# A change to a kernel

A Trainium2 kernel in raw Bass. Each change is traced through the code before it is run; then its result is given, and at the end why.

## The inputs

From the reference program:

~~~python
D_MODEL = 1024
BATCH = 1
SEQ = 256
DEPTH = 1
FOX_HEADS = 8
FOX_HEAD_DIM = 64
FOX_WIDTH = FOX_HEADS * FOX_HEAD_DIM
RET_HEADS = 4
RET_HEAD_DIM = 128
RET_WIDTH = RET_HEADS * RET_HEAD_DIM
MIX_WIDTH = FOX_WIDTH + RET_WIDTH
D_FF = 4 * D_MODEL
Q_BLOCK = 128
RET_CHUNK = 128
ROPE_BASE = 10000.0
EPS = 1e-6
N_MOD = 6
IN_COLS = 4 * FOX_WIDTH + FOX_HEADS + 4 * RET_WIDTH
DEPTH_2 = 2
NSA_HEADS = 8
NSA_KV_GROUPS = 2
NSA_HPG = NSA_HEADS // NSA_KV_GROUPS
NSA_HEAD_DIM = 64
NSA_WIDTH = NSA_HEADS * NSA_HEAD_DIM
NSA_KV_WIDTH = NSA_KV_GROUPS * NSA_HEAD_DIM
NSA_N_KV = 6
CMP_BLOCK = 32
CMP_STRIDE = 16
SEL_BLOCK = 64
SEL_TOP_N = 16
WINDOW = 512
NSA_QBLOCK = 64
POOL_WINDOWS = (2, 4, 8, 16)
POOL_GROUPS = len(POOL_WINDOWS)
POOL_WIDTH = D_MODEL - NSA_WIDTH
POOL_GROUP_DIM = POOL_WIDTH // POOL_GROUPS
A_IN = NSA_WIDTH + NSA_N_KV * NSA_KV_WIDTH + 3 * NSA_HEADS + POOL_WIDTH
GLA_HEADS = 4
GLA_KEY_WIDTH = D_MODEL // 2
GLA_VAL_WIDTH = D_MODEL
GLA_GATE_RANK = 16
def setup_inputs(seed=0):
    out = dict(first_inputs(seed))
    for name, value in second_inputs(seed + 1).items():
        if name != "x":
            out[name + "_2"] = value
    return out
def setup_inputs(seed=0):
    import zlib
    import numpy as np
    out = dict(_drawn_inputs(seed))
    spreads = {}
    factors = {'q_norm_gain': 8.0,
     'k_norm_gain': 8.0,
     'fox_out_gain': 8.0,
     'ret_out_gain': 7.239,
     'a_cmp_pos_2': 7.672,
     'a_cmp_b1_2': 54.69,
     'c_gate_b_2': 5.543}
    for name, (base, spread) in spreads.items():
        noise = np.random.default_rng([zlib.crc32(name.encode()), seed]).standard_normal(out[name].shape)
        drawn = base * np.exp(spread * noise) if base else spread * noise
        out[name] = __import__('jax').numpy.asarray(drawn.astype(out[name].dtype))
    for name, factor in factors.items():
        out[name] = (out[name] * factor).astype(out[name].dtype)
    return out
~~~

## The kernel

This version passes the check below. Parts that the changes do not touch are left out, as marked.

~~~python
from contextlib import ExitStack
import concourse.bass as bass
from concourse import mybir
F32 = mybir.dt.float32
F32R = mybir.dt.float32r
BF16 = mybir.dt.bfloat16
ACT = mybir.ActivationFunctionType
ALU = mybir.AluOpType
AX = mybir.AxisListType.X
P = 128
D = 1024
S = 256
NT = S // P
KC = D // P
# ... lines 15 to 23 left out
BLK = 4
KPT = 2
FFB = 256
MLP_STEPS = FF // FFB
MLP_TILES = 4 * MLP_STEPS
# ... lines 29 to 32 left out
A_IN = [(512, 512), (0, 512), (1024, 280), (1304, 512)]
# ... lines 34 to 38 left out
T_AIN = T_MLP0 + MLP_TILES
T_AOUT = T_AIN + BLK * len(A_IN)
# ... lines 41 to 73 left out
def units(n):
    return 4 * (n - 1) - (4 if n > 4 else 0)
# ... lines 76 to 85 left out
NCMP = 15
HC = 8 * NCMP
# ... lines 88 to 112 left out
    decay = np.zeros((P, 4, S), np.float64)
# ... lines 114 to 118 left out
    bands = np.zeros((P, 4, 384), np.float64)
# ... lines 120 to 130 left out
def block_program(nc, dram, out):
    with ExitStack() as ctx:
        def sb(name, shape, dt=F32):
            return ctx.enter_context(nc.sbuf_tensor(name, shape, dt))
        def sem(name):
            return ctx.enter_context(nc.semaphore(name))
# ... lines 137 to 141 left out
        hT_hi, hT_lo = hT[:, :, 0, :], hT[:, :, 1, :]
        acc = sb("acc", [P, 6 * D])
        rows = sb("rows", [P, 2, D])
        proj = sb("proj", [P, NT, 3072])
        qT = sb("qT", [P, 2 * D])
        kT = sb("kT", [P, 2 * D])
        uhi = sb("uhi", [P, 2, 512], F32R)
        ulo = sb("ulo", [P, 2, 512], F32R)
        sc = sb("sc", [P, 2, 512])
# ... lines 151 to 157 stand in the diff
        identb = sb("identb", [P, P], BF16)
# ... lines 159 to 169 stand in the diff
        bfor = sb("bfor", [P, 8])
        junk = sb("junk", [P, 1])
# ... lines 172 to 174 left out
        bn = sb("bn", [P, NT, 16])
        nhalf = sb("nhalf", [P, 8])
# ... lines 177 to 183 stand in the diff
        dec = sb("dec", [P, 4, 4])
        PJ = ctx.enter_context(nc.psum_tensor("PJ", [P, 4, 512], F32))
        AT = ctx.enter_context(nc.psum_tensor("AT", [P, 4, 512], F32))
        ident = cst[:, C_ID:C_ID + P]
        raw_full = [sem(f"raw_full{i}") for i in range(RAW)]
        hi_done = sem("hi_done")
        raw_done = sem("raw_done")
        w_used = sem("w_used")
        half_done = sem("half_done")
        prod_done = sem("prod_done")
        bank_free = [sem("bank_free0"), sem("bank_free1")]
        ld_c, ld_cst, ld_row, ld_tab, ld_sel, ld_sm = [sem(n) for n in (
# ... lines 196 to 209 left out
        tr_done, hThi_done, hTlo_done = sem("tr_done"), sem("hThi_done"), sem("hTlo_done")
        wsm_hi_done, wsm_done = sem("wsm_hi_done"), sem("wsm_done")
        dseq, aseq = sem("dseq"), sem("aseq")
        gt_sig = sem("gt_sig")
        ffT_mm, ffT_done, ff_mm, ff_abs, ff_ln, ff_done, cum_mm, cum_done = [sem(n) for n in (
            "ffT_mm", "ffT_done", "ff_mm", "ff_abs", "ff_ln", "ff_done", "cum_mm", "cum_done")]
        qk_norm, hd_tr, hd_done = sem("qk_norm"), sem("hd_tr"), sem("hd_done")
        at_mm, at_max, at_exp, at_tr, at_trd, at_pv, at_out = [sem(n) for n in (
            "at_mm", "at_max", "at_exp", "at_tr", "at_trd", "at_pv", "at_out")]
        rope_done, rt_tr, rt_done, rs_mm, rp_done, rv_mm = [sem(n) for n in (
            "rope_done", "rt_tr", "rt_done", "rs_mm", "rp_done", "rv_mm")]
        x_upd = sem("x_upd")
        up_out, uhi_done, ulo_done, usq, up_mm, up_tr = [sem(n) for n in (
# ... lines 223 to 228 stand in the diff
        ct_tr, ct_done, cv_mm, pm_mm, pm_done, py_mm, pl_hi, pl_lo, at_w, on_hi, on_lo = [sem(n) for n in (
            "ct_tr", "ct_done", "cv_mm", "pm_mm", "pm_done", "py_mm", "pl_hi", "pl_lo", "at_w", "on_hi", "on_lo")]
        ld_mix, ld_nsm, ld_nsa, ld_gla = sem("ld_mix"), sem("ld_nsm"), sem("ld_nsa"), sem("ld_gla")
        aT_mm, aT_done, z_mm, z_abs, z_ln, loga_done, b_mm, eb_done, kz_done = [sem(n) for n in (
            "aT_mm", "aT_done", "z_mm", "z_abs", "z_ln", "loga_done", "b_mm", "eb_done",
            "kz_done")]
        g_tr, g_trd, ga_mm, ga_done, up_st, st_done, go_mm = [sem(n) for n in (
            "g_tr", "g_trd", "ga_mm", "ga_done", "up_st", "st_done", "go_mm")]
        stored = sem("stored")
        def bank(pb, t):
            if pb == 2:
                return AT[:, 2 + t, :]
            return PJ[:, 2 * (1 - pb if pb < 2 else pb % 2) + t, :]
        B_IN, B_OUT = 0, 8
        B_MLP0, B_AIN = 10, 12
        B_AOUT, B_MLP1, B_CIN = 16, 18, 20
# ... lines 245 to 247 left out
        RQ, RK = RG, FK
        VCB, PCT, CSB = 1816, 2328, 2584
# ... lines 250 to 258 stand in the diff
        NF = len(GRP)
        up_banks = lambda j: slice(0, 2) if j % 2 else slice(2, 4)
# ... lines 261 to 263 left out
        def rows_of(t):
            return slice(t * P, (t + 1) * P)
# ... lines 266 to 269 left out
        u4 = lambda a: a[:, :, :].rearrange("p a (b s) -> p (a b) s", b=2)
# ... lines 271 to 369 left out
        def _(pool):
# ... lines 371 to 376 left out
            def bcast(dst, src):
                return pool.dma_start(dst, src.unsqueeze(0).broadcast_to([P, src.shape[0]]))
# ... lines 379 to 386 left out
            nc.gpsimd.memset(kT[64:P, :], 0.0).then_inc(acc_zero, 1)
            pool.wait_ge(h0_lo, KC)
            pool.wait_ge(acc_zero, 4)
            nc.gpsimd.memset(qT[64:P, :], 0.0).then_inc(acc_zero, 1)
            pool.wait_ge(acc_zero, 5)
            pool.dma_start(qT[64:72, :], dram["sel_c"]).then_inc(ld_sel, 16)
            pool.dma_start(kT[96:104, :], dram["sel_c"]).then_inc(ld_sel, 16)
            for c in (S_FQ, S_FK):
                rsqrt(c, 8)
                rsqrt(c + 8, 8)
# ... lines 397 to 410 stand in the diff
                bcast(rows[:, 1, :], dram[b][n // 2]).then_inc(ld_row, 16)
            load_ln(0)
            rsqrt(S_N2, 1)
# ... lines 414 to 423 stand in the diff
            pool.dma_start(acc[:, KPOS:KPOS + 32].rearrange("p (i m) -> p i m", i=2),
# ... lines 425 to 430 left out
            pool.wait_ge(pl_lo, 4)
            pool.wait_ge(on_lo, 2)
            bcast(acc[:, GB:GB + 512], dram["c_gate_b_2"][0]).then_inc(ld_gla, 16)
            bcast(acc[:, NG:NG + 256], dram["c_norm_g_2"][0]).then_inc(ld_gla, 16)
# ... lines 435 to 456 left out
        def _(act):
            order = [0]
            def link(ins):
                order[0] += 1
                ins.then_inc(aseq, 1)
                act.wait_ge(aseq, order[0])
# ... lines 463 to 581 left out
            act.dma_start(bfor[:, :], dram["b_forget"].broadcast_to([P, 8])).then_inc(ld_sm, 16)
# ... lines 583 to 590 left out
            act.wait_ge(ld_sm, 64)
            nc.scalar.activation(qkgain[:, 2:3], qkgain[:, 0:1], ACT.Copy, scale=0.125).then_inc(cast_done, 1)
# ... lines 593 to 599 stand in the diff
                nc.scalar.activation(lf[:, 3, :], lf[:, 2, :], ACT.Ln, bias=1.0).then_inc(ff_ln, 1)
            def head_squares(b):
                act.wait_ge(w_used, T_IN + 10 + b)
                for t in range(NT):
                    if b > 0:
                        act.wait_ge(sc_free, 2 * (b - 1) + t + 1)
                    nc.scalar.activation(sc[:, t, :], bank(b, t), ACT.Square).then_inc(sq_done, 1)
            def minus_cum():
                act.wait_ge(cum_mm, 1)
                act.wait_ge(acc_zero, 4)
                nc.scalar.activation(kT[64:72, :].rearrange("r (h s) -> r h s", h=8),
                                     AT[64:72, 1, 0:S].unsqueeze(1).broadcast_to([8, 8, S]), ACT.Copy,
                                     scale=-1.0).then_inc(cum_done, 1)
            def probs_out(n):
                act.wait_ge(at_tr, n + 1)
                if n >= 2:
                    act.wait_ge(at_pv, n - 1)
                nc.scalar.activation(prT[:, n % 2, :], AT[:, 2, :], ACT.Copy).then_inc(at_trd, 1)
            def heads_out(f):
# ... lines 619 to 625 left out
                nc.scalar.activation(dst[:, 4 * j:4 * j + 4, rows_of(t)],
                                     AT[0:64, 2 + f % 2, :].rearrange("d (h s) -> d h s", h=4), ACT.Copy,
                                     scale=gain).then_inc(hd_done, 1)
            def block_out(pb, s_end, col, n=512, scale=1.0):
                act.wait_ge(w_used, s_end)
                for t in range(NT):
                    nc.scalar.activation(proj[:, t, col:col + n], bank(pb, t)[:, 0:n], ACT.Copy, scale=scale)\
                        .then_inc(bank_free[pb % 2], 1)
            def exps(n):
                br, t, heads = GROUPS[n]
                act.wait_ge(at_max, n + 1)
                if n >= 2:
                    act.wait_ge(at_tr, n - 1)
                w = 512 // len(heads)
                for u, h in enumerate(heads):
                    ins = nc.scalar.activation(pr[:, n % 2, u * w:(u + 1) * w], AT[:, S_BANK[n], u * w:(u + 1) * w],
                                               ACT.Exp, bias=nmax[:, n % 2, u:u + 1],
                                               accum_out=rsum[:, t, 8 * br + h:8 * br + h + 1])
                ins.then_inc(at_exp, 1)
# ... lines 645 to 711 left out
            mod_row_out(5)
            hi_to(T_AIN + 1)
# ... lines 714 to 719 stand in the diff
                    nc.scalar.activation(
# ... lines 721 to 727 stand in the diff
                b = AT[0:n, 2 if f == 7 else 2 + f % 2, :]
                nc.scalar.activation(dst, b if len(dst.shape) == 2 else b.rearrange("d (h s) -> d h s", h=4),
# ... lines 730 to 739 stand in the diff
                ins.then_inc(c_z, 1)
            def gelu_exp():
                act.wait_ge(c_e, 1)
                nc.scalar.activation(gel[:, 3, :], gel[:, 2, :], ACT.Exp, scale=-GELU_C).then_inc(c_gel, 1)
            def branch_gates():
                act.wait_ge(bank_free[0], 2 * ((B_AIN + 2) // 2) + 2)
                nc.scalar.activation(proj[:, :, N_GT:N_GT + 24], proj[:, :, N_GT:N_GT + 24], ACT.Exp,
                                     scale=-1.0).then_inc(gate_exp, 1)
            def cmp_exp():
                act.wait_ge(cs_sub, 1)
                nc.scalar.activation(proj[:, 0, CSB:CSB + 240], proj[:, 0, CSB:CSB + 240], ACT.Exp).then_inc(cs_exp, 1)
            def cmp_out():
                act.wait_ge(ct_tr, 1)
                nc.scalar.activation(proj[0:HC, 0, PCT:PCT + S], AT[0:HC, 0, 0:S], ACT.Copy).then_inc(ct_done, 1)
            def u_out():
                act.wait_ge(w_used, T_AIN + 16)
                for t in range(NT):
                    nc.scalar.activation(proj[:, t, N_U:N_U + 512], bank(B_AIN + 3, t), ACT.Copy).then_inc(bank_free[1], 1)
            def means_out():
                for k in range(2):
                    act.wait_ge(pm_mm, k + 1)
                    nc.scalar.activation(proj[:, 1, RT_ + 512 * k:RT_ + 512 * (k + 1)], PJ[:, k, :],
                                         ACT.Copy).then_inc(pm_done, 1)
# ... lines 763 to 769 stand in the diff
                act.wait_ge(cv_mm, 1)
                act.wait_ge(w_used, T_AOUT)
                nc.scalar.activation(hT_hi[:, 0:4, rows_of(t)], AT[:, NSA_O[t], :].rearrange("p (c s) -> p c s", c=4),
                                     ACT.Copy).then_inc(on_hi, 1)
# ... lines 774 to 787 stand in the diff
            tiles(T_AOUT, T_AOUT + 4, {
                0: [lambda: exps(14)], 1: [lambda: exps(15)], 2: [lambda: exps(16)],
# ... lines 790 to 862 left out
        def _(dve):
            order = [0]
            def link(ins):
                order[0] += 1
                ins.then_inc(dseq, 1)
                dve.wait_ge(dseq, order[0])
# ... lines 869 to 1070 left out
            def maxima(n):
                u = len(GROUPS[n][2])
                dve.wait_ge(at_mm, n + 1)
                if n >= 2:
                    dve.wait_ge(at_exp, n - 1)
                nc.vector.tensor_reduce(nmax[:, n % 2, 0:u], AT[:, S_BANK[n], :].rearrange("p (u k) -> p u k", u=u),
                                        AX, ALU.max, negate=True).then_inc(at_max, 1)
            def probs_out(n):
                dve.wait_ge(at_tr, n + 1)
                if n >= 2:
                    dve.wait_ge(at_pv, n - 1)
                nc.vector.tensor_copy(prT[:, n % 2, :], AT[:, 2, :]).then_inc(at_trd, 1)
# ... lines 1083 to 1094 left out
                variance(col, n, width)
            def fox_final(t):
# ... lines 1097 to 1109 stand in the diff
                    cos = cst[:, C_COS + P * t:C_COS + P * (t + 1)].unsqueeze(1).broadcast_to([P, 4, P])
                    sin = cst[:, C_SIN + P * t:C_SIN + P * (t + 1)].unsqueeze(1).broadcast_to([P, 4, P])
# ... lines 1112 to 1116 left out
                    ins.then_inc(bank_free[b % 2], 1)
                    dve.wait_ge(bank_free[b % 2], 2 * (b // 2) + t + 1)
# ... lines 1119 to 1128 stand in the diff
                    variance(S_RO + 4 * t, 4, P)
                dve.wait_ge(hd_tr, 8)
# ... lines 1131 to 1193 left out
            for t in range(NT):
                for h in range(2):
                    add_gated(B_MLP0, t, h, (T_AIN, T_AIN), mod(5)).then_inc(src_ready, 1)
                for j in range(2):
                    quarter_lo(3, 2 * t + j)
# ... lines 1199 to 1205 stand in the diff
                        own = slice(64 * a, 64 * a + 64)
                        src = kT[own, i * 512:(i + 1) * 512].rearrange("d (g c j) -> d j g c", g=2, j=16)
                        dst = acc[own, KB + 480 * i:KB + 480 * (i + 1)].rearrange("d (b m g c) -> d b m g c", b=2, m=8, g=2)
                        for b in range(2):
                            pos = acc[own, KPOS + 16 * i + 8 * b:KPOS + 16 * i + 8 * b + 8]
# ... lines 1211 to 1216 stand in the diff
                link(ts(gel[:, 1, :], gel[:, 1, :], 0.044715, 1.0, ALU.mult, ALU.add))
                tt(gel[:, 2, :], gel[:, 1, :], gel[:, 0, :], ALU.mult).then_inc(c_e, 1)
            def gelu_end():
# ... lines 1220 to 1223 left out
                nc.vector.tensor_copy(proj[0:64, 1, GVR:GVR + HC].rearrange("e (g a c) -> e g a c", g=2, a=4),
                                      gel[:, 5, 30:60].rearrange("e (g c) -> e g c", g=2).unsqueeze(2).broadcast_to(
# ... lines 1226 to 1232 stand in the diff
            gate_of = proj[:, :, N_GT:N_GT + 24].rearrange("p t (h b) -> p t h b", b=3)
            def gates_out():
# ... lines 1235 to 1239 left out
            cs = csf.rearrange("p (t h c) -> p t h c", t=NT, h=8)
            csr = csf.rearrange("p (r c) -> p r c", c=NCMP)
            m01 = cst[:, C_M01:C_M01 + 30].rearrange("p (t c) -> p t c", t=NT).unsqueeze(2).broadcast_to([P, NT, 8, NCMP])
# ... lines 1243 to 1249 stand in the diff
            def cmp_probs():
                dve.wait_ge(cs_exp, 1)
# ... lines 1252 to 1257 left out
                tt(csr, csr, wide(cred[:, 2, :], NCMP), ALU.mult).then_inc(cs_p, 1)
            def weigh(n):
                br, t, heads = GROUPS[n]
                dve.wait_ge(at_exp, n + 1)
                h = slice(8 * br + heads[0], 8 * br + heads[-1] + 1)
                v = rinv[:, t, h]
                link(ts(v, rsum[:, t, h], 1e-30, None, ALU.max))
                link(nc.vector.reciprocal(v, v))
                link(tt(v, v, gate_of[:, t, heads[0]:heads[-1] + 1, 1 + br], ALU.mult))
                p_ = pr[:, n % 2, :].rearrange("p (u k) -> p u k", u=len(heads))
                tt(p_, p_, wide(v, 512 // len(heads)), ALU.mult).then_inc(at_w, 1)
            def nsa_lo(t):
                dve.wait_ge(on_hi, t + 1)
                tt(hT_lo[:, 0:4, rows_of(t)], AT[:, NSA_O[t], :].rearrange("p (c s) -> p c s", c=4),
                   hT_hi[:, 0:4, rows_of(t)].bitcast(F32), ALU.subtract).then_inc(on_lo, 1)
# ... lines 1273 to 1286 stand in the diff
            }, range(12, 15))
            tiles(T_AOUT, T_AOUT + 4, {
# ... lines 1289 to 1399 left out
        def _(pe):
# ... lines 1401 to 1419 left out
            def tile_part(o, s, t, hi, lo, k0, n=512, start=False, stop=False):
                for kk in range(KPT):
                    w = slice(512 * kk, 512 * kk + n)
                    ins = three(o[:, 0:n], hi[:, k0 + kk, rows_of(t)], lo[:, k0 + kk, rows_of(t)], whi[:, s % SPL, w],
                                wlo[:, s % SPL, w], start and kk == 0, stop and kk == KPT - 1)
                return ins
# ... lines 1426 to 1436 left out
            def first_block(pb, s0, stage, turn1):
                for t in range(NT):
# ... lines 1439 to 1443 left out
                    for i in range(BLK):
                        if i % 2 == 0:
                            pe.wait_ge(hTlo_done, units(stage) + 2 * t + i // 2 + 1)
                        if t == 0:
                            pe.wait_ge(raw_done, raw_of(s0 + i) + 1)
# ... lines 1449 to 1461 stand in the diff
                s = s0 + 4 + q
# ... lines 1463 to 1465 left out
                if t == NT - 1:
                    ins.then_inc(w_used, 1)
# ... lines 1468 to 1476 left out
            def small(n, done):
                for k in range(KC):
                    mm(AT[0:2 * n, 0, 0:S], wsm2[:, k, 0:2 * n], hT_hi[:, k, :], start=k == 0, stop=False,
                       skip_group_check=True)
                    ins = mm(AT[0:n, 0, 0:S], wsm2[:, k, 0:n], hT_lo[:, k, :], start=False, stop=k == KC - 1,
                             skip_group_check=True)
# ... lines 1483 to 1490 left out
            def mlp(m, s0, pb, stage, src, early=None, spare=None):
# ... lines 1492 to 1573 left out
                for t in range(NT):
# ... lines 1575 to 1578 left out
                    for j, f, h in parts:
# ... lines 1580 to 1590 left out
                        elif t == NT - 1 and h == 1:
                            ins.then_inc(w_used, 1)
                        elif t == NT - 1 and last:
                            ins.then_inc(half_done, 1)
            def softmax_scores(n):
                br, t, heads = GROUPS[n]
                fox = n < NF
# ... lines 1598 to 1600 left out
                kw = P * (t + 1)
                n_heads = len(heads)
# ... lines 1603 to 1613 stand in the diff
                if n == 0:
                    pe.wait_ge(hd_done, 8)
                if n >= NF:
                    pe.wait_ge(at_w, n - NF + 1)
# ... lines 1618 to 1806 left out
                mod_bcast(5, 2)
            mlp(0, T_MLP0, B_MLP0, 2, from_q, quarters(3, from_x, (0, 1)), gate_f_row)
# ... lines 1809 to 1829 stand in the diff
                    pe.wait_ge(kb_done, i + 1)
                    for m in range(16):
                        ins = mm(AT[0:64, 0, 32 * i:32 * i + 30], acc[:, 1024 * i + 64 * m:1024 * i + 64 * (m + 1)],
                                 acc[:, KB + 480 * i + 30 * m:KB + 480 * i + 30 * (m + 1)], start=m == 0, stop=m == 15)
# ... lines 1834 to 1850 stand in the diff
                for t in range(NT):
                    ins = nc.tensor.transpose(AT[0:HC, 0, t * P:(t + 1) * P], proj[:, 0, CSB + HC * t:CSB + HC * (t + 1)],
# ... lines 1853 to 1858 left out
            def cmp_values():
                pe.wait_ge(ct_done, 1)
                for t in range(NT):
                    for c in range(4):
                        ins = mm(AT[:, NSA_O[t], c * P:(c + 1) * P], proj[0:HC, 0, VCB + c * P:VCB + (c + 1) * P],
                                 proj[0:HC, 0, PCT + t * P:PCT + (t + 1) * P], start=started(t, {0, 1}), stop=False,
                                 skip_group_check=True)
# ... lines 1866 to 1876 stand in the diff
                pe.wait_ge(at_trd, n + 1)
# ... lines 1878 to 1882 left out
                for e in range(2):
# ... lines 1884 to 1887 left out
                    else:
                        for kt in range(NT):
                            ins = mm(o[:, c0:c0 + P], proj[:, kt, v0:v0 + 64],
                                     prT[:, n % 2, (2 * e + kt) * P:(2 * e + kt + 1) * P], start=started(t, {e}),
                                     stop=br == 1 and kt == 1, skip_group_check=True)
                ins.then_inc(at_pv, 1)
# ... lines 1894 to 1905 stand in the diff
                pe.wait_ge(pm_done, 2)
# ... lines 1907 to 1911 left out
            S_, T_, V_ = nsa_scores, nsa_probs, nsa_values
            between = {
                4: [lambda: nsa_transposes(0), lambda: nsa_transposes(1)], 5: [lambda: nsa_transposes(2)],
                7: [compress], 8: [lambda: nsa_transposes(3), lambda: nsa_transposes(4)],
                9: [lambda: nsa_transposes(5), lambda: nsa_transposes(6), compress2],
                10: [lambda: S_(6)],
                11: [lambda: S_(7), lambda: cmp_scores((0,))],
                12: [lambda: T_(6), lambda: S_(8), lambda: cmp_scores((1,))],
                13: [lambda: V_(6), lambda: nsa_transposes(7), lambda: T_(7), lambda: S_(9)],
                14: [lambda: V_(7), cmp_transposes, lambda: T_(8), lambda: S_(10)],
                15: [cmp_values, lambda: V_(8), lambda: T_(9), lambda: S_(11), pool_bands, lambda: V_(9), lambda: T_(10), lambda: S_(12),
                     pool_mix, lambda: V_(10), lambda: T_(11), lambda: S_(13)],
            }
            mixer(B_AIN, T_AIN, 3, quarters(3, from_x, (2, 3), [(mod_row, 8)]), [n for _, n in A_IN], between)
            between = {0: [lambda: V_(11), lambda: T_(12), lambda: S_(14)],
                       1: [lambda: V_(12), lambda: T_(13), lambda: S_(15)],
                       2: [lambda: V_(13), lambda: T_(14), lambda: S_(16)],
                       3: [lambda: V_(14), lambda: T_(15), lambda: S_(17)]}
# ... lines 1930 to 1936 stand in the diff
            out_tile(B_AOUT, T_AOUT, 0, 0, 0)
            V_(15)
# ... lines 1939 to 2037 left out
def kernel(**inputs):
# ... lines 2039 to 2043 left out
    arrays, dram = {}, {}
    for name, a in list(((n, inputs[n]) for n in _INS)) + list(constants().items()):
        a = _np.ascontiguousarray(a)
        arrays[f"in_{name}_dram"] = a
        dram[name] = nc.dram_tensor(f"in_{name}_dram", a.shape, _mybir.dt.from_np(a.dtype), kind="ExternalInput").ap()
# ... lines 2049 to 2052 left out
~~~

## The check

Each version is built for the chip and then run in the instruction-level simulator with its race detector on. The run must end, and the outputs must be finite and agree with the reference within bounds. A version can fail by a data race, a semaphore race, a deadlock, NaN or inf, wrong values, a read of memory that it has not written, or a refusal by the build. The simulator fills memory that was never written with NaN and refuses most reads of bytes that still belong to an earlier tile.

## Change 1, to the kernel above

~~~diff
--- before.py
+++ after.py
@@ -151,7 +151,7 @@
         pr = sb("pr", [P, 2, 512])
         prT = sb("prT", [P, 2, 512])
         cst = sb("cst", [P, C_SBUF])
-        tab = sb("tab", [P, 1536])
+        kst = sb("kst", [P, 4, 512], F32R)
         blocks4 = lambda a: a.rearrange("p (b s) -> p b s", b=4)
         u_slot = lambda j: (blocks4(uhi[:, j % 2, :]), blocks4(ulo[:, j % 2, :])) if j < MLP_STEPS - 1 else \
             (hT_hi[:, 0:4, P:], hT_lo[:, 0:4, P:])
@@ -159,11 +159,11 @@
         negb = sb("negb", [P, P], BF16)
         wsm = sb("wsm", [P, KC, 16])
         wsm2 = sb("wsm2", [P, KC, 32], F32R)
-        lfT = sb("lfT", [16, S])
+        lfT = rows[0:16, 1, 0:S]
         cvec = sb("cvec", [P, 4, KC])
         pscale = sb("pscale", [P, 4])
         fgain = acc[:, 0:512]
-        rgain = tab[:, 1024:1536]
+        decay, rgain, bands = kT[:, 0:1024], kT[:, 1024:1536], qT[:, 0:1536]
         modc = sb("modc", [P, 4 * BLK])
         xT = qT[:, :].rearrange("p (k s) -> p k s", k=KC)
         qkgain = sb("qkgain", [64, 3])
@@ -177,7 +177,8 @@
         nmax = sb("nmax", [P, 2, 4])
         rsum = sb("rsum", [P, NT, 16])
         rinv = sb("rinv", [P, NT, 16])
-        nsm = sb("nsm", [64, 194])
+        nsm = sb("nsm", [64, 258])
+        kcst = sb("kcst", [P, 2, 2, 16], F32R)
         gel = sc[0:64, 0, 0:360].rearrange("p (a b) -> p a b", a=6)
         cred = sb("cred", [P, 4, 16])
         aT = sc[0:32, 1, 0:S]
@@ -223,6 +224,7 @@
             "up_out", "uhi_done", "ulo_done", "usq", "up_mm", "up_tr")]
         cross_out = sem("cross_out")
         gate_exp = sem("gate_exp")
+        nt_lo, kc_hi = sem("nt_lo"), sem("kc_hi")
         nt_tr, nt_done, kb_done, c_mm, c_z, c_e, c_gel, c2_mm, c2_done, cs_mm, cs_sub, cs_exp, cs_p = [sem(n) for n in (
             "nt_tr", "nt_done", "kb_done", "c_mm", "c_z", "c_e", "c_gel", "c2_mm", "c2_done", "cs_mm", "cs_sub",
             "cs_exp", "cs_p")]
@@ -250,9 +252,13 @@
         RT_, GVR = 1816, 2840
         N_U = 1304
         N_GT = 1280
-        KB, KPOS, POOLW, KDUP = 2048, 3008, 5056, 1304
+        KB, KPOS, POOLW, KDUP = 2048, 3008, 5632, 1304
+        QD, KD = 3040, 5088
+        K_HI = (2, 0)
         LOGA, ST, GB, NG, GW2 = 0, 1024, 4096, 4608, 4864
         S_N1, S_FQ, S_FK, S_FO, S_RO, S_N2, S_LN, S_GO = 0, 2, 18, 34, 50, 58, 62, 70
+        q_stack = lambda h: (uhi, ulo)[h // 4][:, :, :].rearrange("p a s -> p (a s)")[:, S * (h % 4):S * (h % 4 + 1)]
+        q_tile = lambda j, t: (uhi, ulo)[j][:, :, :].rearrange("p a (b s) -> p (a b) s", b=2)[:, :, t * P:(t + 1) * P]
         GRP = [(0, [0, 1, 2, 3]), (0, [4, 5, 6, 7]), (1, [0, 1]), (1, [2, 3]), (1, [4, 5]), (1, [6, 7])]
         HEAD_ORDER = [0, 1, 4, 5, 2, 3, 6, 7]
         GROUPS = [(br, t, heads) for br in (0, 0, 1) for t, heads in GRP]
@@ -397,14 +403,14 @@
             pool.wait_ge(mod_mm, 4)
             pool.dma_start(cst[:, C_MIX:], dram["const_c"][:, C_MIX:C_SBUF]).then_inc(ld_mix, 16)
             bcast(fgain, dram["fox_out_gain"].rearrange("a h d -> (a h d)")).then_inc(ld_mix, 16)
-            bcast(rgain, dram["ret_out_gain"].rearrange("a h d -> (a h d)")).then_inc(ld_mix, 16)
-            pool.dma_start(tab[:, 0:1024], dram["decay_c"]).then_inc(ld_mix, 16)
             for t in range(NT):
                 rsqrt(S_FO + 8 * t, 8)
+            pool.wait_ge(at_mm, NF)
+            pool.dma_start(decay, dram["decay_c"]).then_inc(ld_tab, 16)
+            bcast(rgain, dram["ret_out_gain"].rearrange("a h d -> (a h d)")).then_inc(ld_tab, 16)
             for t in range(NT):
                 rsqrt(S_RO + 4 * t, 4)
             pool.wait_ge(src_ready, units(2))
-            pool.dma_start(tab[:, :], dram["bands_c"]).then_inc(ld_tab, 16)
             def load_ln(n):
                 g, b = (("ln1_g_2", "ln1_b_2"), ("ln2_g_2", "ln2_b_2"))[n % 2]
                 bcast(rows[:, 0, :], dram[g][n // 2]).then_inc(ld_row, 16)
@@ -414,10 +420,13 @@
             rsqrt(S_N2 + 1, 1)
             pool.dma_start(nsm[:, 64:66], dram["a_cmp_b1_2"][0].rearrange("i e -> e i"),
                            allow_slow_non_contiguous=True).then_inc(ld_nsm, 16)
-            pool.dma_start(nsm[:, 66:194].rearrange("e (i d) -> e i d", i=2),
-                           dram["a_cmp_w2_2"][0].rearrange("i e d -> e i d")).then_inc(ld_nsm, 16)
+            for c in range(2):
+                pool.dma_start(nsm[:, 66 + 64 * c:130 + 64 * c], dram["a_cmp_w2_2"][0][0]).then_inc(ld_nsm, 16)
+            pool.dma_start(nsm[:, 194:258], dram["a_cmp_w2_2"][0][1]).then_inc(ld_nsm, 16)
             pool.dma_start(pscale[:, :], dram["a_pool_scale_2"].rearrange("a (g d) -> d (a g)", d=P),
                            allow_slow_non_contiguous=True).then_inc(ld_nsm, 16)
+            pool.wait_ge(tr_done, units(3))
+            pool.dma_start(bands, dram["bands_c"]).then_inc(ld_tab, 16)
             pool.wait_ge(src_ready, units(4))
             pool.dma_start(acc[:, 0:KB].rearrange("p (i m e) -> p i m e", i=2, m=16),
                            dram["a_cmp_w1_2"][0].rearrange("i (m p) e -> p i m e", p=P)).then_inc(ld_nsa, 16)
@@ -593,7 +602,7 @@
             nc.scalar.activation(wsm2[:, :, 0:8], wsm[:, :, 0:8], ACT.Copy).then_inc(wsm_hi_done, 1)
             def ff_turned():
                 act.wait_ge(ffT_mm, 1)
-                nc.scalar.activation(lfT[:, :], AT[0:16, 0, 0:S], ACT.Copy).then_inc(ffT_done, 1)
+                nc.scalar.activation(lfT, AT[0:16, 0, 0:S], ACT.Copy).then_inc(ffT_done, 1)
             def ff_logs():
                 act.wait_ge(ff_abs, 1)
                 link(nc.scalar.activation(lf[:, 2, :], lf[:, 1, :], ACT.Exp, scale=-1.0))
@@ -714,6 +723,22 @@
             for q in range(4):
                 quarter_hi(3, q)
                 hi_to(T_AIN + 3) if q == 1 else None
+            def keys_twice(src, t):
+                nc.scalar.activation(acc[:, KD + 256 * t:KD + 256 * (t + 1)].rearrange("p (g a d) -> p g a d", g=2, a=2),
+                                     src.rearrange("p (g d) -> p g d", g=2).unsqueeze(2).broadcast_to([P, 2, 2, 64]), ACT.Copy)
+            def queries_out():
+                act.wait_ge(w_used, T_AIN + 8)
+                for t in range(NT):
+                    nc.scalar.activation(
+                        acc[:, QD + D * t:QD + D * (t + 1)].rearrange("p (h a d) -> p h a d", h=8, a=2),
+                        bank(B_AIN + 1, t).rearrange("p (h d) -> p h d", h=8).unsqueeze(2).broadcast_to([P, 8, 2, 64]),
+                        ACT.Copy, scale=0.125).then_inc(bank_free[(B_AIN + 1) % 2], 1)
+            def window_out():
+                act.wait_ge(w_used, T_AIN + 12)
+                for t in range(NT):
+                    keys_twice(bank(B_AIN + 2, t)[:, 0:128], t)
+                    nc.scalar.activation(proj[:, t, 1152:1304], bank(B_AIN + 2, t)[:, 128:280], ACT.Copy)\
+                        .then_inc(bank_free[B_AIN % 2], 1)
             def keys_out():
                 act.wait_ge(w_used, T_AIN + 4)
                 for t in range(NT):
@@ -721,7 +746,8 @@
                         proj[:, t, KDUP:KDUP + 512].rearrange("p (c a d) -> p c a d", c=4, a=2),
                         bank(B_AIN, t)[:, 0:256].rearrange("p (c d) -> p c d", c=4).unsqueeze(2).broadcast_to([P, 4, 2, 64]),
                         ACT.Copy)
-                    nc.scalar.activation(proj[:, t, 768:1024], bank(B_AIN, t)[:, 256:512], ACT.Copy)\
+                    keys_twice(bank(B_AIN, t)[:, 256:384], t)
+                    nc.scalar.activation(proj[:, t, 896:1024], bank(B_AIN, t)[:, 384:512], ACT.Copy)\
                         .then_inc(bank_free[B_AIN % 2], 1)
             def nt_out(f, dst, n=64):
                 act.wait_ge(nt_tr, f + 1)
@@ -730,10 +756,10 @@
                                      ACT.Copy).then_inc(nt_done, 1)
             def q_out(f):
                 t, j = (f - 3) // 2, (f - 3) % 2
-                nt_out(f, qT[0:64, :].rearrange("d (h s) -> d h s", h=8)[:, 4 * j:4 * j + 4, rows_of(t)])
+                nt_out(f, q_tile(j, t), P)
             def hidden_bias():
                 act.wait_ge(c_mm, 1)
-                act.wait_ge(ld_nsm, 48)
+                act.wait_ge(ld_nsm, 80)
                 for i in range(2):
                     ins = nc.scalar.activation(gel[:, 0, 30 * i:30 * i + 30], AT[0:64, 0, 32 * i:32 * i + 30], ACT.Identity,
                                                bias=nsm[:, 64 + i:65 + i])
@@ -763,7 +789,7 @@
             def pooled_hi():
                 for g in range(4):
                     act.wait_ge(py_mm, g // 2 + 1)
-                    nc.scalar.activation(u4(uhi)[:, g, :], PJ[:, 2 + g // 2, (g % 2) * S:(g % 2 + 1) * S], ACT.Copy,
+                    nc.scalar.activation(hT_hi[:, 4 + g, :], PJ[:, 2 + g // 2, (g % 2) * S:(g % 2 + 1) * S], ACT.Copy,
                                          scale=pscale[:, g:g + 1]).then_inc(pl_hi, 1)
             def nsa_hi(t):
                 act.wait_ge(at_pv, PV_DONE[1][t])
@@ -774,14 +800,14 @@
             tiles(T_AIN, T_AOUT, {
                 3: [keys_out],
                 4: [lambda f=f: nt_out(f, kT[:, f * 512:(f + 1) * 512], P) for f in range(2)],
-                5: [lambda: nt_out(2, kT[0:64, 1024:1536])],
-                7: [lambda: block_out(B_AIN + 1, T_AIN + 8, 0, scale=0.125), hidden_bias],
+                5: [lambda: nt_out(2, kst[:, K_HI[0], :], P)],
+                7: [queries_out, hidden_bias],
                 8: [gelu_exp] + [lambda f=f: q_out(f) for f in (3, 4)],
                 9: [lambda f=f: q_out(f) for f in (5, 6)],
                 10: [lambda: exps(6)],
-                11: [lambda: block_out(B_AIN + 2, T_AIN + 12, 1024, 280), branch_gates, lambda: exps(7)],
+                11: [window_out, branch_gates, lambda: exps(7)],
                 12: [lambda: exps(8)],
-                13: [cmp_exp, lambda: nt_out(7, kT[0:64, 1536:2048]), lambda: exps(9)],
+                13: [cmp_exp, lambda: nt_out(7, kst[:, K_HI[1], :], P), lambda: exps(9)],
                 14: [cmp_out, lambda: exps(10)],
                 15: [u_out, lambda: exps(11), means_out, lambda: exps(12), pooled_hi, lambda: exps(13)],
             }, range(12, 15))
@@ -1097,13 +1123,13 @@
                 rstd_wait()
                 o = proj[:, t, FQ:FQ + 512]
                 link(tt(heads8(o), heads8(o), wide(rstd[:, S_FO + 8 * t:S_FO + 8 * t + 8], 64), ALU.mult))
-                dve.wait_ge(ld_mix, 64)
+                dve.wait_ge(ld_mix, 32)
                 link(tt(o, o, fgain, ALU.mult))
                 dve.wait_ge(bank_free[0], 4)
                 tt(o, o, proj[:, t, OG:OG + 512], ALU.mult).then_inc(src_ready, 1)
             def rotate(b, dst, k):
                 dve.wait_ge(w_used, T_IN + BLK * (b + 1))
-                dve.wait_ge(ld_mix, 64)
+                dve.wait_ge(ld_mix, 32)
                 dve.wait_ge(hd_tr, 8)
                 for t in range(NT):
                     xh = bank(b, t).rearrange("p (h d) -> p h d", h=4)
@@ -1119,10 +1145,11 @@
                     link(tt(proj[:, t, dst:dst + 512], sc[:, 0, :], sc[:, 1, :], ALU.add))
                     dve.nop().then_inc(rope_done, 1)
             def decayed(h):
+                dve.wait_ge(ld_tab, 32) if h == 0 else None
                 dve.wait_ge(rs_mm, h + 1)
                 p_ = (pr, prT)[h // 2][:, h % 2, :]
-                tt(p_[:, 0:S], AT[:, h % 2, 0:S], tab[:, S * h:S * (h + 1)], ALU.mult)
-                tt(p_[:, S:S + P], AT[:, h % 2, S:S + P], tab[:, S * h:S * h + P], ALU.mult).then_inc(rp_done, 1)
+                tt(p_[:, 0:S], AT[:, h % 2, 0:S], decay[:, S * h:S * (h + 1)], ALU.mult)
+                tt(p_[:, S:S + P], AT[:, h % 2, S:S + P], decay[:, S * h:S * h + P], ALU.mult).then_inc(rp_done, 1)
             def ret_norm():
                 for t in range(NT):
                     dve.wait_ge(sq_done, 8 + t + 1)
@@ -1199,7 +1226,7 @@
                 lo_to(T_AIN + 3)
             def block_keys():
                 dve.wait_ge(ld_nsa, 48)
-                dve.wait_ge(ld_nsm, 48)
+                dve.wait_ge(ld_nsm, 80)
                 for i in range(2):
                     dve.wait_ge(nt_done, i + 1)
                     for a in range(2):
@@ -1211,6 +1238,15 @@
                             ins = tt(dst[:, b], src[:, a::2, :, b:b + NCMP],
                                      pos.unsqueeze(2).unsqueeze(3).broadcast_to([64, 8, 2, NCMP]), ALU.add)
                     ins.then_inc(kb_done, 1)
+            def q_low(f):
+                t, j = (f - 3) // 2, (f - 3) % 2
+                dve.wait_ge(nt_done, f + 1)
+                own = q_tile(j, t)[64:P]
+                tt(own, AT[64:P, 2 + f % 2, :].rearrange("d (h s) -> d h s", h=4), own.bitcast(F32), ALU.subtract)\
+                    .then_inc(nt_lo, 1)
+            def k_low(f, br):
+                dve.wait_ge(nt_done, f + 1)
+                tt(kst[:, K_HI[br] + 1, :], AT[:, 2, :], kst[:, K_HI[br], :].bitcast(F32), ALU.subtract).then_inc(nt_lo, 1)
             def gelu_start():
                 dve.wait_ge(c_z, 1)
                 link(tt(gel[:, 1, :], gel[:, 0, :], gel[:, 0, :], ALU.mult))
@@ -1226,7 +1262,12 @@
                                           [64, 2, 4, NCMP])).then_inc(c_gel, 1)
             def compressed_out():
                 dve.wait_ge(c2_mm, 1)
-                nc.vector.tensor_copy(gel[:, 0, 0:30], AT[0:64, 0, 64:94]).then_inc(c2_done, 1)
+                kc = AT[:, 0, 64:94].rearrange("p (g c) -> p g c", g=2)
+                nc.vector.tensor_copy(kcst[:, :, :, NCMP:16], nhalf[:, 0:4].rearrange("p (a g c) -> p a g c", a=2, g=2))\
+                    .then_inc(c2_done, 1)
+                nc.vector.tensor_copy(kcst[:, 0, :, 0:NCMP], kc).then_inc(kc_hi, 1)
+                dve.wait_ge(kc_hi, 1)
+                tt(kcst[:, 1, :, 0:NCMP], kc, kcst[:, 0, :, 0:NCMP].bitcast(F32), ALU.subtract).then_inc(c2_done, 1)
                 tt(proj[0:HC, 0, VCB:VCB + 512].rearrange("r (h d) -> r h d", h=8),
                    AT[0:HC, 0, 96:160].unsqueeze(1).broadcast_to([HC, 8, 64]),
                    cst[0:HC, C_HM:C_HM + 8].unsqueeze(2).broadcast_to([HC, 8, 64]), ALU.mult).then_inc(c2_done, 1)
@@ -1243,7 +1284,7 @@
             mng = cst[:, C_MNG:C_MNG + 30].rearrange("p (t c) -> p t c", t=NT).unsqueeze(2).broadcast_to([P, NT, 8, NCMP])
             def cmp_max():
                 dve.wait_ge(cs_mm, 2)
-                link(tt(cs, AT[:, 0, 256:496].rearrange("p (t h c) -> p t h c", t=NT, h=8), m01, ALU.mult))
+                link(tt(cs, AT[:, 0, 256:512].rearrange("p (t h c) -> p t h c", t=NT, h=8)[:, :, :, 0:NCMP], m01, ALU.mult))
                 link(tt(cs, cs, mng, ALU.add))
                 link(nc.vector.tensor_reduce(cred[:, 0, :], csr, AX, ALU.max))
                 tt(csr, csr, wide(cred[:, 0, :], NCMP), ALU.subtract).then_inc(cs_sub, 1)
@@ -1273,14 +1314,15 @@
             def pooled_lo():
                 for g in range(4):
                     dve.wait_ge(pl_hi, 2 * (g // 2) + 2)
-                    stt(u4(ulo)[:, g, :], PJ[:, 2 + g // 2, (g % 2) * S:(g % 2 + 1) * S], pscale[:, g:g + 1],
-                        u4(uhi)[:, g, :].bitcast(F32), ALU.mult, ALU.subtract).then_inc(pl_lo, 1)
+                    stt(hT_lo[:, 4 + g, :], PJ[:, 2 + g // 2, (g % 2) * S:(g % 2 + 1) * S], pscale[:, g:g + 1],
+                        hT_hi[:, 4 + g, :].bitcast(F32), ALU.mult, ALU.subtract).then_inc(pl_lo, 1)
             tiles(T_AIN, T_AOUT, {
-                5: [block_keys], 7: [gelu_start], 8: [gelu_end], 9: [compressed_out],
+                5: [block_keys, lambda: k_low(2, 0)], 7: [gelu_start], 8: [gelu_end, lambda: q_low(3), lambda: q_low(4)],
+                9: [compressed_out, lambda: q_low(5), lambda: q_low(6)],
                 10: [lambda: maxima(6)],
                 11: [gates_out, lambda: weigh(6), lambda: maxima(7)],
                 12: [lambda: maxima(8), lambda: probs_out(6), lambda: weigh(7), cmp_max],
-                13: [lambda: maxima(9), lambda: probs_out(7), cmp_probs, lambda: weigh(8)],
+                13: [lambda: maxima(9), lambda: k_low(7, 1), lambda: probs_out(7), cmp_probs, lambda: weigh(8)],
                 14: [lambda: maxima(10), lambda: probs_out(8), lambda: weigh(9)],
                 15: [lambda: maxima(11), lambda: probs_out(9), lambda: weigh(10), lambda: maxima(12), lambda: probs_out(10),
                      lambda: weigh(11), pooled_lo, lambda: maxima(13), lambda: probs_out(11), lambda: weigh(12)],
@@ -1449,13 +1491,14 @@
                         ins = tile_part(bank(pb, t), s0 + i, t, hT_hi, hT_lo, KPT * i, 512, i == 0, i == BLK - 1)
                         if t == NT - 1:
                             ins.then_inc(w_used, 1)
-            def out_first(pb, s0, q):
+            def out_first(pb, s0, q, hi=None, lo=None):
                 h, i = q // 2, q % 2
                 pe.wait_ge(raw_done, raw_of(s0 + q) + 1)
                 for t in range(NT):
                     if i == 0:
                         bank_wait(pb + h, t)
-                    ins = tile_part(bank(pb + h, t), s0 + q, t, u4(uhi), u4(ulo), KPT * i, start=i == 0)
+                    ins = tile_part(bank(pb + h, t), s0 + q, t, u4(uhi) if hi is None else hi, u4(ulo) if lo is None else lo, KPT * i,
+                                    start=i == 0)
                 ins.then_inc(w_used, 1)
             def out_tile(pb, s0, k0, t, q):
                 h, i = q // 2, q % 2
@@ -1603,11 +1646,16 @@
                 mm(AT[:, S_BANK[n], :].rearrange("p (u k) -> p u k", u=n_heads)[:, :, kw - P:kw], identb[:, :],
                    negb[:, :].unsqueeze(1).broadcast_to([P, n_heads, P]), start=True, stop=False, skip_group_check=True)
                 for u, h in enumerate(heads):
-                    rows = slice(0, 104) if fox else slice(0, 64)
-                    q = qT[rows, h * S + t * P:h * S + (t + 1) * P]
-                    k0 = h * S if fox else (1024, 1536)[br] + S * (h // 4)
+                    cols = slice(h * S + t * P, h * S + (t + 1) * P)
                     o = AT[:, S_BANK[n], u * kw:(u + 1) * kw]
-                    ins = mm(o, q, kT[rows, k0:k0 + kw], start=False, stop=True, skip_group_check=True)
+                    if fox:
+                        ins = mm(o, qT[0:104, cols], kT[0:104, h * S:h * S + kw], start=False, stop=True,
+                                 skip_group_check=True)
+                        continue
+                    for part in range(2):
+                        k0 = S * (h // 4)
+                        ins = mm(o, q_stack(h)[:, rows_of(t)], kst[:, K_HI[br - 1] + part, k0:k0 + kw], start=False, stop=part == 1,
+                                 skip_group_check=True)
                 ins.then_inc(at_mm, 1)
             def prob_transposes(n):
                 pe.wait_ge(at_exp, n + 1)
@@ -1809,21 +1857,23 @@
             def nsa_transposes(f):
                 if f < 3:
                     pe.wait_ge(bank_free[0], 2 * (B_AIN // 2) + 2)
-                    srcs = [proj[:, t, 512 + P * f + 64 * g:512 + P * f + 64 * (g + 1)] for g in range(2) for t in range(NT)]
+                    srcs = [acc[:, KD + 256 * t + P * g:KD + 256 * t + P * (g + 1)] for g in range(2) for t in range(NT)]
                     if f < 2:
                         srcs = [proj[:, t, KDUP + P * (2 * f + g):KDUP + P * (2 * f + g + 1)] for g in range(2) for t in range(NT)]
                 elif f < 7:
                     t, j = (f - 3) // 2, (f - 3) % 2
                     pe.wait_ge(bank_free[1], 2 * ((B_AIN + 1) // 2) + 2)
-                    srcs = [proj[:, t, 64 * (4 * j + a):64 * (4 * j + a + 1)] for a in range(4)]
+                    srcs = [acc[:, QD + D * t + P * (4 * j + a):QD + D * t + P * (4 * j + a + 1)] for a in range(4)]
                 else:
                     pe.wait_ge(bank_free[0], 2 * ((B_AIN + 2) // 2) + 2)
                     pe.wait_ge(at_trd, NF + 1)
-                    srcs = [proj[:, t, 1024 + 64 * g:1024 + 64 * (g + 1)] for g in range(2) for t in range(NT)]
+                    srcs = [acc[:, KD + 256 * t + P * g:KD + 256 * t + P * (g + 1)] for g in range(2) for t in range(NT)]
                 if 2 <= f < 7:
                     pe.wait_ge(nt_done, f - 1)
+                if 4 <= f < 7:
+                    pe.wait_ge(nt_lo, f - 3 if f > 4 else 1)
                 for c, a in enumerate(srcs):
-                    ins = nc.tensor.transpose(AT[0:P if f < 2 else 64, 2 if f == 7 else 2 + f % 2, c * P:(c + 1) * P], a, ident)
+                    ins = nc.tensor.transpose(AT[:, 2 if f == 7 else 2 + f % 2, c * P:(c + 1) * P], a, ident)
                 ins.then_inc(nt_tr, 1)
             def compress():
                 for i in range(2):
@@ -1834,17 +1884,18 @@
                 ins.then_inc(c_mm, 1)
             def compress2():
                 pe.wait_ge(c_gel, 2)
-                mm(AT[0:64, 0, 64:94], nsm[:, 66:130], gel[:, 5, 0:30], start=True, stop=True)
-                mm(AT[0:HC, 0, 96:160], proj[0:64, 1, GVR:GVR + HC], nsm[:, 130:194], start=True, stop=True)\
+                mm(AT[:, 0, 64:94], nsm[:, 66:194], gel[:, 5, 0:30], start=True, stop=True)
+                mm(AT[0:HC, 0, 96:160], proj[0:64, 1, GVR:GVR + HC], nsm[:, 194:258], start=True, stop=True)\
                     .then_inc(c2_mm, 1)
             def cmp_scores(tiles):
-                pe.wait_ge(c2_done, 2)
-                pe.wait_ge(nt_done, 7)
+                pe.wait_ge(c2_done, 3)
+                pe.wait_ge(nt_lo, 5)
                 for t in tiles:
                     for h in range(8):
-                        ins = mm(AT[:, 0, 256 + HC * t + NCMP * h:256 + HC * t + NCMP * (h + 1)],
-                                 qT[0:64, h * S + t * P:h * S + (t + 1) * P],
-                                 gel[:, 0, NCMP * (h // 4):NCMP * (h // 4 + 1)], start=True, stop=True)
+                        for part in range(2):
+                            ins = mm(AT[:, 0, 256 + P * t + 16 * h:256 + P * t + 16 * (h + 1)],
+                                     q_stack(h)[:, rows_of(t)],
+                                     kcst[:, part, h // 4, :], start=part == 0, stop=part == 1)
                 ins.then_inc(cs_mm, 1)
             def cmp_transposes():
                 pe.wait_ge(cs_p, 1)
@@ -1866,11 +1917,13 @@
                 ins.then_inc(cv_mm, 1)
             def nsa_scores(n):
                 if n == NF:
-                    pe.wait_ge(nt_done, 7)
+                    pe.wait_ge(nt_lo, 5)
+                if n == NF + 6:
+                    pe.wait_ge(nt_lo, 6)
                 softmax_scores(n)
             def nsa_probs(n):
                 if n == NF + 1:
-                    pe.wait_ge(nt_done, 8)
+                    pe.wait_ge(nt_lo, 6)
                 prob_transposes(n)
             def nsa_values(n):
                 br, t, heads = GROUPS[n]
@@ -1894,12 +1947,12 @@
             def pool_bands():
                 pe.wait_ge(bank_free[0], 2 * ((B_AIN + 2) // 2) + 2)
                 pe.wait_ge(bank_free[1], 2 * ((B_AIN + 3) // 2) + 2)
-                pe.wait_ge(ld_tab, 16)
+                pe.wait_ge(ld_tab, 48)
                 for g in range(4):
                     o = PJ[:, g // 2, (g % 2) * S:(g % 2 + 1) * S]
                     u = lambda t: proj[:, t, N_U + P * g:N_U + P * (g + 1)]
-                    mm(o, u(0), tab[:, 384 * g:384 * g + S], start=True, stop=False)
-                    ins = mm(o[:, P:S], u(1), tab[:, 384 * g + S:384 * (g + 1)], start=False, stop=True)
+                    mm(o, u(0), bands[:, 384 * g:384 * g + S], start=True, stop=False)
+                    ins = mm(o[:, P:S], u(1), bands[:, 384 * g + S:384 * (g + 1)], start=False, stop=True)
                     if g % 2:
                         ins.then_inc(pm_mm, 1)
             def pool_mix():
@@ -1930,7 +1983,7 @@
             for q in range(4):
                 if q == 0:
                     pe.wait_ge(pl_lo, 4)
-                out_first(B_AOUT, T_AOUT, q)
+                out_first(B_AOUT, T_AOUT, q, hT_hi[:, 4:8, :], hT_lo[:, 4:8, :])
                 for step in between[q]:
                     step()
             pe.wait_ge(on_lo, 1)
~~~

### Trace

1. The hunks in order.
   - `tab` goes and `kst` [128, 4, 512] F32R arrives. `lfT` becomes a view of `rows`. `decay`, `rgain` and `bands` become views of `kT` and `qT`.
   - `nsm` grows to 258 columns and `kcst` is new.
   - New semaphores `nt_lo` and `kc_hi`; new constants `POOLW`, `QD`, `KD`, `K_HI = (2, 0)`; new views `q_stack` and `q_tile` over `uhi`/`ulo`.
   - Pool: `ld_mix` loses two loads, `ld_tab` now counts three, `ld_nsm` counts five.
   - Activation: `keys_twice`, `queries_out` and `window_out` write `acc`; `q_out` targets `uhi`/`ulo`; `nt_out(2)` and `nt_out(7)` target `kst`; pooled values go to `hT_hi[:, 4:8]`.
   - Vector: `q_low`, `k_low`, the `kcst` build in `compressed_out`, a 16-column pitch in `cmp_max`, and `pooled_lo` into `hT_lo`.
   - Tensor: two-part score matmuls from `kst`, new transpose sources, `nt_lo` waits, and `out_first` with given operands.

2. Space. Removed per partition: 6144 bytes of `tab` and 1024 of `lfT`. Added: 8192 of `kst`, 256 for `nsm`, 256 for `kcst`. Net growth is 1536 bytes. The total cannot be formed from the printed lines.

3. DMA counts. `ld_mix` gets the constants (16) and `fgain` (32), and both waits now ask 32. `ld_tab` gets `decay` (16), `rgain` (32), `bands` (48); `decayed` asks 32 at h = 0 and `pool_bands` asks 48. Could `bands` fill the 32 early? It is issued only after `tr_done` reaches units(3) = 8, after the retention work that `decayed` feeds. `ld_nsm`: 16 + 2·16 + 16 + 16 = 80, and both waits ask 80. The counts agree.

4. The aliases. `decay` lands in `kT` after `pool.wait_ge(at_mm, NF)`. The forget-attention scores are the printed readers of `kT`, and all six groups are counted by then. `rgain` occupies columns 1024–1535, which the new code no longer uses for NSA keys. `bands` in `qT` waits for units(3) transposes, and queries no longer go to `qT`. The users of `rows` around `lfT`, and any further retention users of `qT` and `kT`, are in left-out lines.

5. The `acc` map. `KB` 2048–3007, `KPOS` 3008–3039, `QD` 3040–5087, `KD` 5088–5599, `POOLW` from 5632 with 512 columns of room to 6144. Nothing overlaps. `mod(5)`, taken as 5120–6143, is read by `add_gated` before `src_ready` completes; `keys_out` waits `w_used` at T_AIN + 4, whose matmuls depend on those sums. That closes.

6. Queries. `queries_out` doubles each head to 128 columns, so a transpose puts q in partitions 0–63 and again in 64–127. `q_out` rounds all of it into `q_tile(j, t)`, and `q_low` replaces 64–127 with the residual. For head 5, `q_stack` gives `ulo` columns 256–511; `q_tile(1, t)` writes row 1 of the four in `ulo`, the same bytes. Writer and reader match. `nt_lo` reaches 1 by `k_low(2, 0)` and 5 after four `q_low` calls. `nsa_transposes(4)` asks 1, 5 asks 2, 6 asks 3, which protect AT banks 2 and 3 from reuse before the residual is taken.

7. Compressed keys. `compressed_out` fills the pad column from `nhalf`, then hi (`kc_hi`), then lo after waiting `kc_hi`, then the values: `c2_done` ends at 3, and `cmp_scores` waits 3. Scores fill 256 + 128t + 16h, up to 511, inside one 2 KiB bank. `cmp_max` reads `[:, :, :, 0:NCMP]` at the same pitch. This closes.

8. Pooled halves. `pooled_hi` writes `hT_hi[:, 4:8]` after `py_mm`. The `pool_bands` matmuls before it wait for `bank_free[1]`, incremented by `u_out` after `w_used` T_AIN + 16, so every input-projection read of `hT` has finished. `out_first` indexes chunks 0–3 of `hT_hi[:, 4:8, :]` and its first call is preceded by `pl_lo` = 4. This closes.

9. NSA keys, the writers. With `K_HI = (2, 0)`, `nt_out(2, kst[:, K_HI[0], :], P)` writes slot 2 with the selected-branch keys, and `k_low(2, 0)` writes `kst[:, K_HI[0] + 1]`, slot 3. `nt_out(7, kst[:, K_HI[1], :], P)` at tile 13 writes slot 0 with the window keys, and `k_low(7, 1)` writes slot 1. These are the only printed writers of the new name.

10. NSA keys, the reader: `kst[:, K_HI[br - 1] + part, k0:k0 + kw]`. Which values does `br` take here? `GROUPS = [(br, t, heads) for br in (0, 0, 1) for t, heads in GRP]` with six entries in `GRP`: n = 0–5 are the forget groups, n = 6–11 have br = 0, n = 12–17 have br = 1. The removed line `(1024, 1536)[br]` confirms 0 and 1, with 0 for the selected keys (old `nt_out(2)` wrote 1024) and 1 for the window keys. So:
    - n = 6, br = 0: `K_HI[-1]` = 0, slots 0 and 1.
    - n = 9, br = 0: the same slots 0 and 1.
    - n = 12 and n = 17, br = 1: `K_HI[0]` = 2, slots 2 and 3.
    The branches are crossed.

11. Is slot 0 written before group 6 reads it? `S_(6)` stands at `10: [lambda: S_(6)]` and waits `pe.wait_ge(nt_lo, 5)`, which covers slots 2, 3 and the queries only. The transposes for slot 0, `nsa_transposes(7)`, are in the list for tile 13, later in the same Tensor stream, after `V_(6)`, which itself needs group 6's probabilities. `nt_out(7)` waits `nt_tr` = 8 from those transposes, so slots 0 and 1 cannot be written before `S_(6)`, `S_(7)` and `S_(8)` read them. The Trainium skill says matmuls start and complete in program order, so no schedule reverses this. The reads at n = 6–8 are ordered before the write, hence no race on them; their bytes were never written.

12. Is `S_(9)` any different? It follows `T_(7)`, which waits `nt_lo` = 6, so slots 0 and 1 hold window keys by then. Groups 9–11 would score the wrong keys with finite numbers, and groups 12–17 would use the selected keys. That comes after group 6.

13. Weighing. The counts, aliases, query stack, compressed scores and pooled halves hold on the printed lines. The certain fault on every schedule is `K_HI[br - 1]`: the first NSA score matmul takes `kst` slots 0 and 1 while nothing has written them. Those bytes are NaN in the simulator, so a NaN report is the nearest alternative name; the swapped branches come later. The forecast is a failure by a read of unwritten memory at group 6.

Verdict before the run: it reads memory that it has not written, or goes out of bounds (chance of passing: 3 in 100).

### Result

The version read memory that it had not written, or went out of bounds.

~~~text
RuntimeError: Attempt to read data for sbuf tensor kst (id: 22) accessed memory that's uninitialized
~~~

## Trying a fix

Steps 10 and 11 found it: `kst` in the message is read by `S_(6)` through `K_HI[br - 1]`, which picks slots 0 and 1 before `nt_out(7)` and `k_low(7, 1)` write them. The reader must index by `br`, as both writers do.

~~~diff
--- before.py
+++ after.py
@@ -1655,5 +1655,5 @@
                     for part in range(2):
                         k0 = S * (h // 4)
-                        ins = mm(o, q_stack(h)[:, rows_of(t)], kst[:, K_HI[br - 1] + part, k0:k0 + kw], start=False, stop=part == 1,
+                        ins = mm(o, q_stack(h)[:, rows_of(t)], kst[:, K_HI[br] + part, k0:k0 + kw], start=False, stop=part == 1,
                                  skip_group_check=True)
                 ins.then_inc(at_mm, 1)
~~~

Groups 6 to 11 now read slots 2 and 3, finished before `nt_lo` reaches 5, and groups 12 to 17 read slots 0 and 1, covered by `nt_lo` = 6. The patch changes no count and no space. The remaining risk is a second fault behind the first, in the left-out users of `rows`, `kT`, `qT` and `acc`, or in the numbers. The printed lines give no sign of one, so a pass is likely. Chance of passing: 93 in 100.

The patched version deadlocked.

~~~text
DeadlockException: Deadlock detected!
simulate(): machine quiescent with 7 timeline(s) still parked — deadlock:
  Core 0: DVE waits for PE, PE waits for DVE.
  The program has branches, so an instruction said to be still to come may never run.
  Core 0: DVE is stuck at I-3694 (EventSemaphore, just before kernel.py:1102): at_mm (Sem161) is 9 and must be >= 10. PE I-6737 (Matmult, kernel.py:1657) would add 1, but comes 10 instructions after I-6726, where PE is stuck; 8 more instructions would add to it.
  Core 0: PE is stuck at I-6726 (EventSemaphore, just before kernel.py:1669): nt_lo (Sem183) is 5 and must be >= 6. DVE I-3697 (TensorTensor, kernel.py:1249) would add 1, but comes 2 instructions after I-3694, where DVE is stuck.
[cut]
~~~

### A second try, on top of the first

The message about `kst` is gone: the first cause was right, and an ordering fault that it hid now shows. DVE holds `at_mm` at 9 and needs 10, in `maxima(9)`; the tenth increment comes from `S_(9)`. PE stands at `nt_lo` 5 and needs 6, in the wait of `nsa_probs` for n = NF + 1, that is `T_(7)`, which precedes `S_(9)` in tile 13. The sixth increment is `k_low(7, 1)`, which change 1 put behind `maxima(9)`. That closes the ring. The wait itself is needed: `k_low(7, 1)` reads bank 2 of `AT`, which `T_(7)` overwrites. So `k_low(7, 1)` must come first on Vector. It needs `nt_done` 8, from `nsa_transposes(7)` before `T_(7)` and from `nt_out(7)` before `exps(9)`. The message is cut after the DVE and PE lines.

~~~diff
--- before.py
+++ after.py
@@ -1323,5 +1323,5 @@
                 11: [gates_out, lambda: weigh(6), lambda: maxima(7)],
                 12: [lambda: maxima(8), lambda: probs_out(6), lambda: weigh(7), cmp_max],
-                13: [lambda: maxima(9), lambda: k_low(7, 1), lambda: probs_out(7), cmp_probs, lambda: weigh(8)],
+                13: [lambda: k_low(7, 1), lambda: maxima(9), lambda: probs_out(7), cmp_probs, lambda: weigh(8)],
                 14: [lambda: maxima(10), lambda: probs_out(8), lambda: weigh(9)],
                 15: [lambda: maxima(11), lambda: probs_out(9), lambda: weigh(10), lambda: maxima(12), lambda: probs_out(10),
~~~

The transposes of step 7 need only `at_trd` = 7, given by `probs_out(6)` in tile 12, and `cmp_exp` ahead of `nt_out(7)` needs `cmp_max`, also in tile 12. So `k_low(7, 1)` can finish, `T_(7)` and `S_(9)` follow, and `maxima(9)` runs. No count or space changes. The risk left is a fault later in the run, such as a left-out user of `qT` meeting `bands`, or the numbers; a pass stays likely. Chance of passing: 88 in 100.

The patched version passed the check.

The run confirms that both faults are gone in the check; the patched version was not run on a chip. The reorder cures the cycle, keeps the `nt_lo` wait and undoes nothing of the change. Try 1's "The printed lines give no sign of one" is false: both waits of the cycle and the order of their steps are printed. Try 2's "must come first on Vector" is too strong: `S_(9)` ahead of `T_(7)` on Tensor would also break the printed cycle (not run). Its "transposes of step 7" are `nsa_transposes(7)`; "need only `at_trd` = 7" omits their `bank_free[0]` wait, at 16.

## Why change 1 failed

The rule for the first fault comes from the code and the message: a reader must use the slot that its wait covers. Before the change `(1024, 1536)[br]` picked the key columns by the same branch number as the writers.

The rule for the second, from the code and the second run: in two in-order streams, no step may wait for an increment that stands behind a wait for a later step of its own stream. Before the change `T_(7)` waited for `nt_done`, raised by `nt_out(7)` on Activation, which stands behind no wait for `S_(9)`.

On a chip `S_(6)` would score stale bytes, and the cycle would hang the kernel (not run).

The trace in hindsight. Steps 9 to 11 decided the first fault. Step 12 is false: "Groups 9–11 would score the wrong keys with finite numbers". The failing version has the same order in tile 13 as the version that deadlocked, so `S_(9)` is never reached. Step 13's "the swapped branches come later" falls with it: groups 9 to 17 never score. The trace missed this deadlock; the patched version does not have it. Step 1 calls `POOLW` a new constant, but the change only moves it from 5056 to 5632. Step 4's "The forget-attention scores are the printed readers of `kT`" leaves out `block_keys`, which reads it later. Step 5 takes the place of `mod(5)` as given and step 4 leaves users of `rows`, `qT` and `kT` to left-out lines; the pass of the patched version speaks against a fault there in the check.

To carry over. When slots are picked by a table indexed with a branch number, evaluate the index for each group and compare it with the writer's slot and the wait before the first read. Where a new step is added to two in-order streams, also follow each wait across both orders for a cycle.
